# A change to a kernel

A Trainium2 kernel in raw Bass. Each change is traced through the code before it is run; then its result is given, and at the end why.

## The inputs

From the reference program:

~~~python
D_MODEL = 1024
BATCH = 1
SEQ = 512
DEPTH = 2
GRID_W = 64
CTX_LEN = 256
EPS = 1e-6
ADA_SCALE = 0.5
HEAD_DIM = 128
BLOCK = 128
A_Q_HEADS = 8
A_KV_HEADS = 2
A_REP = A_Q_HEADS // A_KV_HEADS
WINDOW = 128
B_Q_HEADS = 8
B_KV_HEADS = 2
B_REP = B_Q_HEADS // B_KV_HEADS
ROPE_THETA = 10000.0
A_Q = A_Q_HEADS * HEAD_DIM
A_KV = A_KV_HEADS * HEAD_DIM
B_Q = B_Q_HEADS * HEAD_DIM
B_KV = B_KV_HEADS * HEAD_DIM
ATTN_SPLITS = [A_Q, A_KV, A_KV, A_Q, B_Q, B_KV, B_KV, B_Q]
ATTN_IN = sum(ATTN_SPLITS)
ATTN_WIDTH = A_Q + B_Q
D_INNER = 2 * D_MODEL
SSM_HEAD_DIM = 64
SSM_HEADS = D_INNER // SSM_HEAD_DIM
SSM_GROUPS = 8
D_STATE = 128
D_CONV = 3
SSM_CHUNK = 128
CONV_DIM = D_INNER + 2 * SSM_GROUPS * D_STATE
SSM_SPLITS = [D_INNER, CONV_DIM, 2 * SSM_HEADS]
SSM_IN = sum(SSM_SPLITS)
kernel_name = "hybrid_ctx_prefix_attn_ssd_backbone"
_drawn_inputs = setup_inputs
def setup_inputs(seed: int = 0) -> dict:
    key = jax.random.key(seed)
    ks = jax.random.split(key, 24)
    na = (DEPTH + 1) // 2
    ns = DEPTH // 2
    nrm = lambda k, shape, scale: jax.random.normal(k, shape, jnp.float32) * scale
    dt0 = jnp.exp(jax.random.uniform(ks[16], (ns, 2, SSM_HEADS), jnp.float32, math.log(1e-3), math.log(1e-1)))
    return {
        "x": nrm(ks[0], (BATCH, SEQ, D_MODEL), 1.0),
        "c": nrm(ks[1], (BATCH, D_MODEL), 1.0),
        "ctx": nrm(ks[2], (BATCH, CTX_LEN, D_MODEL), 1.0),
        "c_ctx": nrm(ks[3], (D_MODEL,), 1.0),
        "w_ada": nrm(ks[4], (DEPTH, D_MODEL, 3 * D_MODEL), ADA_SCALE * D_MODEL ** -0.5),
        "b_ada": nrm(ks[5], (DEPTH, 3 * D_MODEL), 0.01),
        "norm_pre": 1.0 + nrm(ks[6], (DEPTH, D_MODEL), 0.05),
        "norm_post": 1.0 + nrm(ks[7], (DEPTH, D_MODEL), 0.05),
        "attn_w_in": nrm(ks[8], (na, D_MODEL, ATTN_IN), D_MODEL ** -0.5),
        "attn_w_out": nrm(ks[9], (na, ATTN_WIDTH, D_MODEL), ATTN_WIDTH ** -0.5),
        "attn_sink": nrm(ks[10], (na, A_Q_HEADS), 0.5),
        "attn_q_norm": 1.0 + nrm(ks[11], (na, HEAD_DIM), 0.05),
        "attn_k_norm": 1.0 + nrm(ks[12], (na, HEAD_DIM), 0.05),
        "ssm_w_in": nrm(ks[13], (ns, D_MODEL, SSM_IN), D_MODEL ** -0.5),
        "ssm_conv_w": nrm(ks[14], (ns, D_CONV, CONV_DIM), D_CONV ** -0.5),
        "ssm_conv_b": nrm(ks[15], (ns, CONV_DIM), 0.01),
        "ssm_dt_bias": dt0 + jnp.log(-jnp.expm1(-dt0)),
        "ssm_a_log": jnp.log(jax.random.uniform(ks[17], (ns, 2, SSM_HEADS), jnp.float32, 1.0, 16.0)),
        "ssm_d": 1.0 + nrm(ks[18], (ns, SSM_HEADS), 0.1),
        "ssm_norm": 1.0 + nrm(ks[19], (ns, D_INNER), 0.05),
        "ssm_w_out": nrm(ks[20], (ns, D_INNER, D_MODEL), D_INNER ** -0.5),
    }
def setup_inputs(seed=0):
    import zlib
    import numpy as np
    out = dict(_drawn_inputs(seed))
    spreads = {}
    factors = {'b_ada': 2.812,
     'norm_post': 2.793,
     'attn_sink': 8.0,
     'attn_q_norm': 8.0,
     'attn_k_norm': 8.0,
     'ssm_conv_b': 8.0,
     'ssm_d': 4.044,
     'ssm_norm': 4.054}
    for name, (base, spread) in spreads.items():
        noise = np.random.default_rng([zlib.crc32(name.encode()), seed]).standard_normal(out[name].shape)
        drawn = base * np.exp(spread * noise) if base else spread * noise
        out[name] = __import__('jax').numpy.asarray(drawn.astype(out[name].dtype))
    for name, factor in factors.items():
        out[name] = (out[name] * factor).astype(out[name].dtype)
    return out
~~~

## The kernel

This version passes the check below. Parts that the changes do not touch are left out, as marked.

~~~python
import concourse.bass as bass
from concourse import mybir
from contextlib import ExitStack
P = 128
D_MODEL, SEQ, CTX = 1024, 512, 256
TOK = CTX + SEQ
TT = TOK // P
CT = CTX // P
KT = D_MODEL // P
EPS = 1e-6
HEADS = 16
GROUPS = 4
SCALE = P ** -0.5
NR = 4
ADA = 3 * KT
ADA_EARLY = 2 * KT
MASKED = -float(2 ** 100)
SSM_GROUPS = 8
# ... lines 19 to 24 left out
def column_places():
    at, where = 0, {}
    for name, n in (("b_ada", 2 * ADA), ("pre", 2 * KT), ("post", 2 * KT), ("conv_w", 3 * 32), ("conv_b", 32),
                    ("ssm_norm", 16), ("q_norm", 1), ("k_norm", 1)):
        where[name] = (at, at + n)
        at += n
    return where, at
# ... lines 32 to 38 left out
def build(nc, io):
    f32, f32r = mybir.dt.float32, mybir.dt.float32r
    ALU, ACT, AX = mybir.AluOpType, mybir.ActivationFunctionType, mybir.AxisListType
    PE_, V_, A_, G_ = nc.tensor, nc.vector, nc.scalar, nc.gpsimd
    ds = bass.ds
    keep = ExitStack()
    def sbuf(stack, name, shape, dt=f32):
        return stack.enter_context(nc.sbuf_tensor(name, shape, dt))
    def psum(name, shape):
        return keep.enter_context(nc.psum_tensor(name, shape, f32))
    def sem(name):
        return keep.enter_context(nc.semaphore(name))
    def f(ap):
        return ap.bitcast(f32)
    wraw = sbuf(keep, "wraw", [P, NR, KT, P])
# ... lines 54 to 66 stand in the diff
    rstd = sbuf(keep, "rstd", [P, 4, 8])
    half = sbuf(keep, "half", [P, 8])
    nothing = sbuf(keep, "nothing", [P, 1])
    gcolx = sbuf(keep, "gcolx", [P, 2, KT, 2])
    psL = [psum("psL0", [P, 512]), psum("psL1", [P, 512])]
    psC = psum("psC", [P, 512])
    psS = psum("psS", [P, 1024])
    psT = psum("psT", [P, 1024])
# ... lines 75 to 86 stand in the diff
        costab = sbuf(s, "costab", [P, SEQ])
        sintab = sbuf(s, "sintab", [P, SEQ])
        maskr = sbuf(s, "maskr", [P, 2, P], f32r)
        Khi = sbuf(s, "Khi", [P, GROUPS, TOK], f32r)
        Klo = sbuf(s, "Klo", [P, GROUPS, TOK], f32r)
# ... lines 92 to 114 left out
    ph.close()
    ph = ExitStack()
    X1 = sbuf(ph, "X1", [P, TT, D_MODEL])
    with ExitStack() as s:
        Yhi = sbuf(s, "Yhi", [P, HEADS, TOK], f32r)
        Ylo = sbuf(s, "Ylo", [P, HEADS, TOK], f32r)
        Yraw = sbuf(s, "Yraw", [P, 2, TOK])
        Yo = sbuf(s, "Yo", [P, TT, D_MODEL])
        grow = sbuf(s, "grow", [P, 2, D_MODEL])
        dg = sbuf(s, "dg", [P, KT, P])
        junk1 = sbuf(s, "junk1", [P, 512])
    h1hi = sbuf(ph, "h1hi", [P, KT, TOK], f32r)
    h1lo = sbuf(ph, "h1lo", [P, KT, TOK], f32r)
    with ExitStack() as s:
        XN = sbuf(s, "XN", [P, TT, D_MODEL])
        HS1 = sbuf(s, "HS1", [P, 2, TOK])
        junk2 = sbuf(s, "junk2", [P, D_MODEL])
# ... lines 132 to 134 left out
    at = 0
    for name, n in (("U", 3 * TOK + SEQ), ("sz", LT * GW), ("E", DIRS * GH * P), ("y1", 2 * GW), ("y2", GW),
                    ("y3", GW), ("yg", GW)):
        places[name] = x1flat[:, at:at + n]
        at += n
# ... lines 140 to 183 left out
    ph.close()
    ph = ExitStack()
    X2 = sbuf(ph, "X2", [P, TT, D_MODEL])
    with ExitStack() as s:
        Y1hi = sbuf(s, "Y1hi", [P, HEADS, SEQ], f32r)
        Y1lo = sbuf(s, "Y1lo", [P, HEADS, SEQ], f32r)
        Y1raw = sbuf(s, "Y1raw", [P, 2, SEQ])
        Yo1 = sbuf(s, "Yo1", [P, LT, D_MODEL])
        grow1 = sbuf(s, "grow1", [P, D_MODEL])
        junk3 = sbuf(s, "junk3", [P, 512])
        dg1 = sbuf(s, "dg1", [P, KT, P])
    s_small = sem("small_loaded")
    s_x = [sem(f"x_loaded{t}") for t in range(TT)]
    s_w = [sem(f"raw_weights_loaded{i}") for i in range(NR)]
    s_const = sem("constants_made")
    s_whi, s_wlo, s_wused = sem("weight_hi"), sem("weight_lo"), sem("weight_used")
    s_ada = sem("modulation_tile_done")
    s_c = sem("silu_c_step")
# ... lines 202 to 216 left out
    s_adal = sem("late_modulation_columns")
# ... lines 218 to 222 left out
    s_xr = sem("x_reloaded")
# ... lines 224 to 228 left out
    NW_KV = 2 * GROUPS
    W_HEAD0 = NW_KV
    W_OUT0 = NW_KV + 2 * HEADS
    USES_ADA = ADA_EARLY // NR
    USES_HEAD0 = USES_ADA + NW_KV // NR
    USES_OUT0 = USES_HEAD0 + HEADS
    LATE_PER = 2 * GROUPS
# ... lines 236 to 238 left out
    W_OUT1 = W_SSM + 4 + 6 * SSM_GROUPS - 4
    USES_SSM = USES_OUT0 + 2 * KT // NR
    TRI_STEPS = 11
    Q_OUT1 = W_OUT1 - W_SSM
    USES_OUT1 = USES_SSM + Q_OUT1 // 3
# ... lines 244 to 250 stand in the diff
    s_x1s = sem("x1_stored")
    s_dt, s_dtp, s_rows1, s_tri = sem("dt_step"), sem("dt_projected"), sem("rows_loaded"), sem("triangles")
    s_aa, s_cum = sem("a_split"), sem("running_sums")
    s_pc, s_pl = sem("tile_ctx_projected"), sem("tile_lat_projected")
    s_cmc, s_cml = sem("conv_mid_ctx"), sem("conv_mid_lat")
# ... lines 256 to 280 left out
        return gtap[:, j, i:i + 1]
    def ssm_w(q):
        return W_SSM + q
    def bcast2(ap, n):
        return ap.unsqueeze(2).broadcast_to([P, n, 2])
# ... lines 286 to 299 stand in the diff
        sp.dma_start(sintab[:], io["sin"]).then_inc(s_tab, 16)
# ... lines 301 to 307 stand in the diff
        def head_loads(j, first):
            for c in range(2):
                sp.wait_ge(s_wlo, 5 + c if first else W_HEAD0 + 2 * (j - 1) + c + 1)
                sp.dma_start(wraw[:, c], io["w_in"][NW_KV + 2 * j + c]).then_inc(s_w[c], 16)
            for c in range(2):
# ... lines 313 to 319 stand in the diff
            sp.wait_ge(s_yst, 16 * j + STORED)
            sp.dma_start(io["y_spill"][j], Yst[:, par, :]).then_inc(s_yst, 16)
        head_loads(0, True)
        head_loads(1, False)
        with sp.Fori(0, (HEADS - 2) // 2) as i:
            for e in range(2):
                head_loads(2 * i + 2 + e, False)
                y_store(2 * i + e, e)
        for c in range(NR):
# ... lines 329 to 335 stand in the diff
        y_store(HEADS - 1, 1)
        sp.wait_ge(s_pv, 3 * HEADS)
        sp.wait_ge(s_y, 3 * HEADS)
        for t in range(TT):
            sp.dma_start(X1[:, t, :], io["xc"][t]).then_inc(s_xr, 16)
        for c in range(NR, 2 * KT):
            sp.wait_ge(s_wlo, W_OUT0 + c - NR + 1)
            sp.dma_start(wraw[:, c % NR], io["w_out0"][c]).then_inc(s_w[c % NR], 16)
        sp.wait_ge(s_wlo, W_OUT0 + 2 * KT)
        sp.dma_start(wraw[:, NR - 1, :, 0:2 * SSM_HEADS], io["w_dt"]).then_inc(s_w[NR - 1], 16)
        def tile_load(q, q3):
            sp.wait_ge(s_wlo, W_SSM + q - 2 if not (isinstance(q, int) and q < 3) else W_OUT0 + 2 * KT - 3 + q)
            sp.dma_start(wraw[:, q3], io["w_ssm"][q]).then_inc(s_w[q3], 16)
# ... lines 349 to 351 left out
        for t in range(LT):
            sp.dma_start(io["x1_spill"][t], X1[:, CT + t, :]).then_inc(s_x1s, 16)
        tile_load(2, 2)
        sp.wait_ge(s_hl, KT + KT)
        sp.dma_start(rows1[:], io["rows"][8:NROWS].partition_broadcast(P)).then_inc(s_rows1, 16)
# ... lines 357 to 360 left out
        def y1_store(g):
            sp.wait_ge(s_yte, LT * (g + 1))
            sp.wait_ge(s_y1st, 16 * g + 16)
            sp.dma_start(io["y1_spill"][g], YT[:]).then_inc(s_y1st, 16)
# ... lines 365 to 370 left out
        def out1_load(c):
            if c < NR - 1:
                sp.wait_ge(s_wlo, W_OUT1 - 2 + c)
            elif c == NR - 1:
                sp.wait_ge(s_wlo, W_DT + 1)
            else:
                sp.wait_ge(s_wlo, W_OUT1 + c - NR + 1)
            sp.dma_start(wraw[:, c % NR], io["w_out1"][c]).then_inc(s_w[c % NR], 16)
        for c in range(NR):
# ... lines 380 to 382 left out
        for t in range(LT):
            sp.dma_start(X2[:, t, :], io["x1_spill"][t]).then_inc(s_x2, 16)
        for c in range(NR, 2 * KT):
            out1_load(c)
        for t in range(LT):
            sp.wait_ge(s_res, 2 * TT + 2 * t + 2)
            sp.dma_start(io["out"][t], X2[:, t, :]).then_inc(s_out, 16)
# ... lines 390 to 398 left out
    def due(s, light, heavy):
        for hs in range(GROUPS):
            if s == hs * BLOCKS + (heavy if hs == GROUPS - 1 else light):
# ... lines 402 to 415 left out
    def free_hi_lo(eng, w, par, tile):
        if isinstance(w, int) and w < 2:
            return
        if isinstance(w, int) and W_DT + 2 > w >= W_OUT0 + 2:
            out_chunk_done(eng, w - 2 - W_OUT0)
        else:
            eng.wait_ge((s_ql, s_gl)[par], tile)
    @block.scalar
    def _(act):
        def weight_hi(tile, par, slot, use):
            w = 2 * tile + par
# ... lines 427 to 434 stand in the diff
                act.wait_ge(s_ssq, t)
            A_.activation(junk0[:], X0[:, t, :], ACT.Square, accum_out=ssq[:, 0, t:t + 1]).then_inc(s_ssq, 1)
        act.wait_ge(s_rstd, 1)
        for t in range(TT):
            A_.activation(X0[:, t, :], X0[:, t, :], ACT.Copy, scale=rstd[:, 0, t:t + 1]).then_inc(s_xn, 1)
        act.wait_ge(s_gain, 1)
        for k in range(KT):
# ... lines 442 to 444 left out
            ps = (psS, psT)[k % 2]
            A_.activation(HS0[:, k % 2, 0:CTX], ps[:, 0:CTX], ACT.Identity, bias=mod[:, k, 1:2],
                          scale=gain[:, 0, k, 1:2])
            A_.activation(HS0[:, k % 2, CTX:TOK], ps[:, CTX:TOK], ACT.Identity, bias=mod[:, k, 0:1],
                          scale=gain[:, 0, k, 0:1]).then_inc(s_hs, 1)
        def q_ctx(e, norm, scale):
            act.wait_ge(s_qc, e + 1)
            if not (isinstance(e, int) and e == 0):
# ... lines 453 to 455 left out
            A_.activation(QR[:, 0:CTX], psC[:, 0:CTX], ACT.Identity, scale=scale).then_inc(s_qcev, 1)
        def q_lat(e, norm, scale):
# ... lines 458 to 460 left out
            A_.activation(QR[:, CTX:TOK], psL[0][:, :], ACT.Identity, scale=scale).then_inc(s_qlev, 1)
# ... lines 462 to 464 left out
        def gate_ctx(e):
            act.wait_ge(s_gc, e + 1)
            A_.activation(TH[:, 0:CTX], psC[:, 0:CTX], ACT.Tanh, scale=0.5).then_inc(s_thc, 1)
        def gate_lat(e):
            act.wait_ge(s_gl, e + 1)
            A_.activation(TH[:, CTX:TOK], psL[1][:, :], ACT.Tanh, scale=0.5).then_inc(s_thl, 1)
        act.wait_ge(s_hl, KT)
        for w in range(2):
            weight_hi(0, w, w, USES_ADA + 1)
        for g in range(GROUPS):
            norm = g >= 2
# ... lines 476 to 489 stand in the diff
            if norm:
                act.wait_ge(s_kn, g - 1)
            else:
                act.wait_ge(s_rope, g + 1)
# ... lines 494 to 499 left out
        for c in range(2):
            weight_hi(W_HEAD0 // 2 + 1, c, c, USES_HEAD0 + 2)
        def attention(r, last):
            for s in range(SLOTS + 3):
                n = SLOTS * r + s
                if (hs := due(s, 6, 8)) is not None and not (last and hs == GROUPS - 1):
                    gate_lat(GROUPS + GROUPS * r + hs + 1)
                if s < SLOTS:
                    hs, b = s // BLOCKS, s % BLOCKS
# ... lines 509 to 513 left out
                    A_.activation(PR[:, s % 2, a:TOK], psS[:, a:TOK], ACT.Exp, bias=nmax[:, s % 2:s % 2 + 1],
                                  scale=SCALE if banded else rq[:, hs % 2, b:b + 1],
                                  accum_out=esum[:, s % 2:s % 2 + 1]).then_inc(s_ex, 1)
# ... lines 517 to 519 left out
                if 1 <= s <= SLOTS:
                    pb = (s - 1) % BLOCKS
                    lo, hi, a = window(pb, (s - 1) // BLOCKS < 2)
# ... lines 523 to 525 left out
                    A_.activation(PThi[:, a // P:TT, (pb % 2) * P:(pb % 2 + 1) * P],
                                  psT[:, a:TOK].rearrange("p (t q) -> p t q", q=P), ACT.Copy).then_inc(s_pth, 1)
# ... lines 528 to 533 left out
                if (hs := due(s, 4, 5)) is not None and not (last and hs == GROUPS - 1):
                    gate_ctx(GROUPS + GROUPS * r + hs + 1)
                    q_hi(GROUPS + GROUPS * r + hs + 1, (hs + 1) % 2)
                    weight_hi(W_HEAD0 // 2 + GROUPS * r + hs + 2, 0, 0, USES_HEAD0 + GROUPS * r + hs + 3)
                if (hs := due(s, 7, 8)) is not None and not (last and hs == GROUPS - 1):
                    weight_hi(W_HEAD0 // 2 + GROUPS * r + hs + 2, 1, 1, USES_HEAD0 + GROUPS * r + hs + 3)
        with act.Fori(0, HEADS // GROUPS - 1) as r:
            attention(r, False)
        attention(HEADS // GROUPS - 1, True)
        def y_load(k):
# ... lines 544 to 546 left out
            act.dma_start(Yraw[:, k % 2, :], io["y_spill"][k]).then_inc(s_yld[k % 2], 16)
        act.wait_ge(s_y, PAIRS * HEADS)
        act.wait_ge(s_yst, 16 * HEADS + STORED)
        y_load(0)
        y_load(1)
        for nh in range(2):
            for c in range(KT):
                w = W_OUT0 + nh * KT + c
                if w >= W_OUT0 + 2:
                    weight_hi(w // 2, w % 2, (w - W_OUT0) % NR, USES_OUT0 + (w - W_OUT0) // NR + 1)
# ... lines 557 to 562 left out
                if nh == 0 and c in (5, 7):
                    v = (c - 5) // 2
                    act.wait_ge(s_gr4, KT * (v + 1))
                    A_.activation(grow[:, v, :], psT[:, :], ACT.Copy).then_inc(s_gre, 1)
            for t in range(TT):
# ... lines 568 to 570 left out
                A_.activation(junk1[:], Yo[:, t, nh * 512:(nh + 1) * 512], ACT.Square, accum_out=ssq[:, 1 + nh, t:t + 1]).then_inc(s_sq2, 1)
        for t in range(TT):
# ... lines 573 to 575 left out
            A_.activation(junk2[:], X1[:, t, :], ACT.Square, accum_out=ssq[:, 0, t:t + 1]).then_inc(s_ssq, 1)
        act.wait_ge(s_rstd, 3)
        act.wait_ge(s_gain, 2)
        for t in range(TT):
            A_.activation(XN[:, t, :], X1[:, t, :], ACT.Copy, scale=rstd[:, 2, t:t + 1]).then_inc(s_xn, 1)
        for k in range(KT):
# ... lines 582 to 585 left out
            A_.activation(HS1[:, k % 2, 0:CTX], ps[:, 0:CTX], ACT.Identity, bias=mod[:, ADA + k, 1:2],
                          scale=gain[:, 1, k, 1:2])
            A_.activation(HS1[:, k % 2, CTX:TOK], ps[:, CTX:TOK], ACT.Identity, bias=mod[:, ADA + k, 0:1],
                          scale=gain[:, 1, k, 0:1]).then_inc(s_hs, 1)
        H2_ = 2 * SSM_HEADS
        def ssm_hi(q, q3, q2):
            act.wait_ge(s_w[q3], 16 * (USES_SSM + 1) + 16 * q)
            A_.activation(whi[:, q2], wraw[:, q3], ACT.Copy).then_inc(s_whi, 1)
        act.wait_ge(s_w[NR - 1], 16 * (USES_SSM + 1))
        out_chunk_done(act, 2 * KT - 2)
        A_.activation(whi[:, 0, :, 0:H2_], wraw[:, NR - 1, :, 0:H2_], ACT.Copy).then_inc(s_whi, 1)
# ... lines 597 to 618 left out
        def conv_ctx(g, i):
            act.wait_ge(s_pc, 3 * g + i + 1)
            A_.activation(U[i][:, 0:CTX], psC[:, 0:CTX], ACT.Identity, bias=tap(3, i),
                          scale=tap(1, i)).then_inc(s_cmc, 1)
        def conv_lat(g, i):
            act.wait_ge(s_pl, 4 * g + i + 1)
            A_.activation(lat(U[i], i), psL[i % 2][:, :], ACT.Identity, bias=tap(3, i),
                          scale=tap(1, i)).then_inc(s_cml, 1)
        def conv_tanh(g, i, first=False):
# ... lines 628 to 631 left out
            A_.activation(CTH[:, 0:SEQ if i == 3 else TOK], U[i], ACT.Tanh).then_inc(s_cth, 1)
# ... lines 633 to 646 left out
        def squares(g, c):
            act.wait_ge(s_yg, LT * g + c + 1)
            A_.activation(y1[:, 0:GW], yg, ACT.Square, accum_out=yss[:, 0:1]).then_inc(s_yq, 1)
        def y_norm(g, c):
            act.wait_ge(s_yr, LT * g + c + 1)
            A_.activation(ynm[:], yg, ACT.Copy, scale=yrs[:, 0:1]).then_inc(s_yn, 1)
        def y_out(g, c):
# ... lines 654 to 657 left out
            for i in range(2):
                last = A_.activation(YT[:, i, c * P:(c + 1) * P], psV[:, i * P:(i + 1) * P], ACT.Copy,
                                     scale=gnorm[:, i:i + 1])
# ... lines 661 to 670 left out
        def ssd(g, last):
# ... lines 672 to 685 left out
            A_.activation(thz[:], psS[:, :], ACT.Tanh, scale=0.5).then_inc(s_tz, 1)
            if not last:
                ssm_hi(2 * g + 2, 1, 0)
            else:
                for c in range(2):
                    act.wait_ge(s_w[c], 16 * (USES_OUT1 + 1))
                    A_.activation(whi[:, (W_OUT1 + c) % 2], wraw[:, c], ACT.Copy).then_inc(s_whi, 1)
# ... lines 693 to 742 left out
        def y1_load(k):
            if k >= 2:
                act.wait_ge(s_yl, HEADS + k - 1)
            act.wait_ge(s_y1st, 16 * (k // 2 + 1) + 16)
            act.dma_start(Y1raw[:, k % 2, :], io["y1_spill"][k // 2, :, k % 2, :]).then_inc(s_y1ld[k % 2], 16)
# ... lines 748 to 750 left out
        for nh in range(2):
            for c in range(KT):
                i = nh * KT + c
                if i >= 2:
                    act.wait_ge(s_w[i % NR], 16 * ((USES_OUT1 if i % NR < 3 else USES_SSM + 1) + i // NR + 1))
                    out1_chunk_done(act, i - 2)
                    A_.activation(whi[:, (W_OUT1 + i) % 2], wraw[:, i % NR], ACT.Copy).then_inc(s_whi, 1)
                if nh == 0:
                    for k in (2 * c, 2 * c + 1):
                        act.wait_ge(s_y1ld[k % 2], 16 * (k // 2 + 1))
                        A_.activation(Y1hi[:, k, :], Y1raw[:, k % 2, :], ACT.Copy).then_inc(s_yh, 1)
                        if 1 <= k < HEADS - 1:
                            y1_load(k + 1)
                if nh == 0 and c == 5:
                    act.wait_ge(s_gr1, KT)
                    A_.activation(grow1[:], psT[:, :], ACT.Copy).then_inc(s_gre1, 1)
            for t in range(LT):
                act.wait_ge(s_yo, 2 * TT + nh * LT + t + 1)
                if nh or t:
                    act.wait_ge(s_sq2, 2 * TT + nh * LT + t)
                A_.activation(junk3[:], Yo1[:, t, nh * 512:(nh + 1) * 512], ACT.Square,
                              accum_out=ssq[:, 1 + nh, t:t + 1]).then_inc(s_sq2, 1)
# ... lines 773 to 785 stand in the diff
                                ALU.add, ALU.mult).then_inc(s_gain, 1)
        for k in range(KT):
            dve.wait_ge(s_hs, k + 1)
            V_.tensor_copy(hhi[:, k, :], HS0[:, k % 2, :]).then_inc(s_hh, 1)
            dve.wait_ge(s_hh, k + 1)
            V_.tensor_tensor(hlo[:, k, :], HS0[:, k % 2, :], f(hhi[:, k, :]), ALU.subtract).then_inc(s_hl, 1)
        H2 = P // 2
        def rope(e):
# ... lines 794 to 800 left out
            V_.tensor_tensor(x, T1[:], T2[:], ALU.add).then_inc(s_rope, 1)
        def variance(u, factor=1.0):
            dve.wait_ge(s_nq, u + 1)
            V_.tensor_scalar(vq[:], psV[:, 0:TT], factor / P, factor * EPS, ALU.mult,
                             ALU.add).then_inc(s_vq, 1)
        def gate(e, par, part):
            if part == 0:
                dve.wait_ge(s_thc, e + 1)
                V_.scalar_tensor_tensor(SG[:, par, 0:CTX], TH[:, 0:CTX], 1.0, psC[:, 0:CTX], ALU.add,
                                        ALU.mult).then_inc(s_sgc, 1)
            else:
                dve.wait_ge(s_thl, e + 1)
                V_.scalar_tensor_tensor(SG[:, par, CTX:TOK], TH[:, CTX:TOK], 1.0, psL[1][:, :], ALU.add,
# ... lines 814 to 816 left out
        for g in range(GROUPS):
# ... lines 818 to 826 left out
            V_.tensor_tensor(Vlo[:, :, vals], psT[:, 0:TOK].rearrange("p (t d) -> p t d", t=TT),
                             f(Vhi[:, :, vals]), ALU.subtract).then_inc(s_vlo, 1)
            if g >= 2:
                dve.wait_ge(s_rkb, g - 1)
                dve.wait_ge(s_rope, g + 1)
                V_.tensor_tensor(QR[:], QR[:], psT[:, 0:TOK], ALU.mult).then_inc(s_kn, 1)
# ... lines 833 to 837 left out
        def attention(r, last):
            for s in range(SLOTS + 3):
                n = SLOTS * r + s
# ... lines 841 to 846 left out
                if s < SLOTS:
                    hs, b = s // BLOCKS, s % BLOCKS
# ... lines 849 to 861 left out
                if s < SLOTS:
                    hs, b = s // BLOCKS, s % BLOCKS
                    if hs < 2:
                        dve.wait_ge(s_es, 2 * BLOCKS * r + s + 1)
                        dve.wait_ge(s_ex, n + 1)
                        V_.tensor_tensor(eall[:, p], esum[:, p], esink[:, p], ALU.add).then_inc(s_ea, 1)
                        dve.wait_ge(s_ea, 2 * BLOCKS * r + s + 1)
                        V_.reciprocal(rinv[:, p], eall[:, p]).then_inc(s_ri, 1)
                    else:
                        dve.wait_ge(s_ex, n + 1)
                        V_.reciprocal(rinv[:, p], esum[:, p]).then_inc(s_ri, 1)
# ... lines 873 to 878 stand in the diff
                    pb = (s - 1) % BLOCKS
                    lo, hi, a = window(pb, (s - 1) // BLOCKS < 2)
                    q = slice((pb % 2) * P, (pb % 2 + 1) * P)
                    dve.wait_ge(s_pth, n)
                    V_.tensor_tensor(PTlo[:, a // P:TT, q], psT[:, a:TOK].rearrange("p (t q) -> p t q", q=P),
                                     f(PThi[:, a // P:TT, q]), ALU.subtract).then_inc(s_ptl, 1)
                if s >= 3 and s % 2:
                    pair = (s - 3) // 2
                    hs, q = pair // PAIRS, pair % PAIRS
                    dve.wait_ge(s_pv, PAIRS * GROUPS * r + pair + 1)
                    if q == 0:
                        dve.wait_ge(s_yst, 16 * (GROUPS * r + hs + 1))
                    V_.tensor_tensor(Yst[:, hs % 2, q * 2 * P:(q + 1) * 2 * P], psV[:, 0:2 * P],
                                     SG[:, hs % 2, q * 2 * P:(q + 1) * 2 * P], ALU.mult).then_inc(s_y, 1)
# ... lines 893 to 901 stand in the diff
            attention(r, False)
        attention(HEADS // GROUPS - 1, True)
        def gate_columns(layer):
            V_.tensor_tensor(gcolx[:, layer], mod[:, layer * ADA + 2 * KT:layer * ADA + 3 * KT, :],
                             bcast2(col("post", layer * KT, KT), KT), ALU.mult).then_inc(s_gate, 1)
# ... lines 907 to 913 left out
        dve.wait_ge(s_adal, HEADS // GROUPS)
        gate_columns(0)
        dve.wait_ge(s_gate, 1)
        for k in range(HEADS):
# ... lines 918 to 926 left out
        V_.tensor_tensor(ssq[:, 3, 0:TT], ssq[:, 1, 0:TT], ssq[:, 2, 0:TT], ALU.add).then_inc(s_var, 1)
        dve.wait_ge(s_var, 2)
        V_.tensor_scalar(vvar[:, 1, 0:TT], ssq[:, 3, 0:TT], 1.0 / D_MODEL, EPS, ALU.mult, ALU.add).then_inc(s_var, 1)
# ... lines 930 to 932 left out
        for t in range(TT):
# ... lines 934 to 938 left out
            V_.tensor_tensor(X1[:, t, :], X1[:, t, :], Yo[:, t, :], ALU.add).then_inc(s_res, 1)
        dve.wait_ge(s_ssq, TT + TT)
        V_.tensor_scalar(vvar[:, 2, 0:TT], ssq[:, 0, 0:TT], 1.0 / D_MODEL, EPS, ALU.mult, ALU.add).then_inc(s_var, 1)
        V_.scalar_tensor_tensor(gain[:, 1], mod[:, ADA + KT:ADA + 2 * KT, :], 1.0, bcast2(col("pre", KT, KT), KT),
                                ALU.add, ALU.mult).then_inc(s_gain, 1)
# ... lines 944 to 958 left out
        V_.tensor_tensor(dt_x, psL[0][:, 0:TT * H2_].rearrange("p (t h) -> p t h", t=TT), rows_b(rows1[:, H2_:2 * H2_]),
                         ALU.add).then_inc(s_dt, 1)
# ... lines 961 to 963 left out
        V_.tensor_scalar(dt_u, dt_e, 1.0, None, ALU.add).then_inc(s_dt, 1)
        dve.wait_ge(s_dt, 5)
        V_.scalar_tensor_tensor(dt_e, dt_u, -1.0, dt_e, ALU.add, ALU.subtract).then_inc(s_ny, 1)
# ... lines 967 to 972 left out
        V_.scalar_tensor_tensor(dt_x, dt_x, 0.0, dt_l, ALU.max, ALU.add).then_inc(s_ny, 1)
# ... lines 974 to 991 left out
        def outer_taps(g, i, u, ps, n, mid, step, done, k):
            dve.wait_ge(mid, k + 1)
            V_.scalar_tensor_tensor(u[:, 1:n], ps[:, 0:n - 1], tap(0, i), u[:, 1:n], ALU.mult, ALU.add).then_inc(step, 1)
            dve.wait_ge(step, k + 1)
            V_.scalar_tensor_tensor(u[:, 0:n - 1], ps[:, 1:n], tap(2, i), u[:, 0:n - 1], ALU.mult,
                                    ALU.add).then_inc(done, 1)
# ... lines 998 to 1001 left out
        def silu(g, i):
            dve.wait_ge(s_cth, 4 * g + i + 1)
            V_.scalar_tensor_tensor(U[i], CTH[:, 0:SEQ if i == 3 else TOK], 1.0, U[i], ALU.add, ALU.mult).then_inc(s_u, 1)
        def group_taps(g):
            at = convh[:].rearrange("p (j b g) -> p j b g", j=4, b=4)
            V_.tensor_copy(gtap[:, :, 0:2], convh[:].rearrange("p (j b) -> p j b", j=4)[:, :, ds(2 * g, 2)])
            V_.tensor_copy(gtap[:, :, 2:4], at[:, :, 2:4, ds(g, 1)].rearrange("p j b g -> p j (b g)")).then_inc(s_nh, 1)
# ... lines 1009 to 1015 left out
        def variance1(g, c):
            dve.wait_ge(s_yq, LT * g + c + 1)
            V_.tensor_scalar(yvv[:, 0:1], yss[:, 0:1], 0.25 / GW, EPS, ALU.mult, ALU.add).then_inc(s_yv, 1)
# ... lines 1019 to 1023 left out
        def ssd(g, last):
# ... lines 1025 to 1034 left out
            V_.tensor_tensor(btlo[:], psT[:, 0:TOK].rearrange("p (t d) -> p t d", t=TT), f(bthi[:]), ALU.subtract).then_inc(s_btl, 1)
# ... lines 1036 to 1038 left out
            V_.scalar_tensor_tensor(sz, thz[:], 1.0, psS[:, :], ALU.add, ALU.mult).then_inc(s_sz, 1)
            dve.wait_ge(s_gp, g + 1)
            for i in range(STEPS):
# ... lines 1042 to 1057 left out
                else:
                    if i > 1:
                        dve.wait_ge(s_Hl, LT * g + i - 1)
                    V_.tensor_tensor(hcur[:], hdec[:], ybank[0], ALU.add).then_inc(s_hc, 1)
# ... lines 1062 to 1064 left out
            for c in range(LT):
                n = LT * g + c
                dve.wait_ge(s_ed, n + 1)
                V_.tensor_tensor(Wm[:], E[:, 0:GH * P], E[:, GH * P:2 * GH * P], ALU.add).then_inc(s_wm, 1)
# ... lines 1069 to 1082 left out
                V_.tensor_tensor(y2, ybank[1][:, P:P + GW], xD[:], ALU.add).then_inc(s_y2, 1)
# ... lines 1084 to 1087 left out
                V_.tensor_tensor(y3, y1[:, 0:GW], y1[:, GW:2 * GW], ALU.add).then_inc(s_y3, 1)
                dve.wait_ge(s_y3, n + 1)
                V_.tensor_tensor(y2, y2, y3, ALU.add).then_inc(s_yy, 1)
# ... lines 1091 to 1101 left out
        for k in range(HEADS):
            dve.wait_ge(s_yh, HEADS + k + 1)
# ... lines 1104 to 1112 left out
        V_.tensor_tensor(ssq[:, 3, 0:LT], ssq[:, 1, 0:LT], ssq[:, 2, 0:LT], ALU.add).then_inc(s_var, 1)
        dve.wait_ge(s_var, 5)
        V_.tensor_scalar(vvar[:, 3, 0:LT], ssq[:, 3, 0:LT], 1.0 / D_MODEL, EPS, ALU.mult, ALU.add).then_inc(s_var, 1)
# ... lines 1116 to 1119 left out
        for t in range(LT):
# ... lines 1121 to 1123 left out
            V_.tensor_tensor(X2[:, t, :], X2[:, t, :], Yo1[:, t, :], ALU.add).then_inc(s_res, 1)
    @block.gpsimd
    def _(pool):
# ... lines 1127 to 1137 left out
        def weight_lo(w, par, slot):
            pool.wait_ge(s_whi, w + 1)
            G_.tensor_tensor(wlo[:, par], wraw[:, slot], f(whi[:, par]), ALU.subtract).then_inc(s_wlo, 1)
# ... lines 1141 to 1274 left out
        for c in range(2, 2 * KT):
            weight_lo(W_OUT1 + c, (W_OUT1 + c) % 2, c % NR)
        pool.wait_ge(s_var, 6)
        inv_sqrt(rstd[:, 3, 0:LT], vvar[:, 3, 0:LT], LT, s_rstd)
    @block.tensor
    def _(pe):
        def mm3(out, a_hi, a_lo, b_hi, b_lo, start, stop):
# ... lines 1282 to 1296 stand in the diff
            ps = (psS, psT)[k % 2]
            if k >= 2:
                pe.wait_ge(s_hs, k - 1)
            for t in range(TT):
                last = PE_.transpose(ps[:, t * P:(t + 1) * P], X0[:, t, k * P:(k + 1) * P], ident[:])
            last.then_inc(s_xt, 1)
        def project(e, kind, part, k0, k1, w, done):
# ... lines 1304 to 1306 left out
            for i in range(k0, k1):
# ... lines 1308 to 1310 left out
                last = PE_.matmul(out, a, b, start=i == 0, stop=i == 3 * KT - 1, skip_group_check=True)
                if i == 3 * KT - 1:
                    last.then_inc(done, 1)
        def ctx_bank_free(e, kind):
            if kind == 0:
                if isinstance(e, int) and e <= GROUPS:
# ... lines 1317 to 1322 left out
        def lat_bank_free(e, kind):
            if kind == 0:
                if not (isinstance(e, int) and e == 0):
                    pe.wait_ge(s_qlev, e)
            elif isinstance(e, int) and e <= GROUPS:
# ... lines 1328 to 1340 left out
        def square_sums(u, e, pairs=None):
            pe.wait_ge(s_qlev, e + 1)
            if not (isinstance(u, int) and u == 0):
# ... lines 1344 to 1346 left out
            for t in range(TT):
                last = PE_.matmul(psV[:, t:t + 1], SQ[:, t * P:(t + 1) * P], ones[:, 0:1],
                                  start=True, stop=True, skip_group_check=True)
            last.then_inc(s_nq, 1)
        def finish_kv(g):
# ... lines 1352 to 1358 left out
            for t in range(TT):
                last = PE_.transpose(psT[:, t * P:(t + 1) * P], TH[:, t * P:(t + 1) * P], ident[:])
            last.then_inc(s_vt, 1)
            if g >= 2:
                pe.wait_ge(s_dgk, g - 1)
                pe.wait_ge(s_vlo, g + 1)
                for t in range(TT):
                    last = PE_.matmul(psT[:, t * P:(t + 1) * P], ones[:], dgk[:, t, :], start=True, stop=True,
                                      skip_group_check=True)
# ... lines 1368 to 1374 left out
        def scores(r, s):
            n = SLOTS * r + s
            hs, b = s // BLOCKS, s % BLOCKS
# ... lines 1378 to 1384 left out
            if hi > lo:
# ... lines 1386 to 1388 left out
                if banded and i >= 1:
                    PE_.matmul(psS[:, a:a + P], identr[:], maskr[:, 0, :], start=False, stop=i == LT - 1,
                               skip_group_check=True)
                if banded and i < LT - 1:
                    PE_.matmul(psS[:, SEQ - P:SEQ], identr[:], maskr[:, 1, :], start=False, stop=True,
                               skip_group_check=True)
            mm3(psS[:, SEQ:TOK], qh, ql, Khi[:, hs, 0:CTX], Klo[:, hs, 0:CTX], True, True).then_inc(s_sc, 1)
        def transposes(r, s):
            n = SLOTS * r + s
            lo, hi, a = window(s % BLOCKS, s // BLOCKS < 2)
# ... lines 1399 to 1409 stand in the diff
        def values(r, pair):
            hs, q = pair // PAIRS, pair % PAIRS
            p = PAIRS * GROUPS * r + pair
            pe.wait_ge(s_ptl, 2 * p + 2)
            if pair:
# ... lines 1415 to 1418 left out
            if q:
                b = 2 * q
                (lo0, hi0, a0), (lo1, hi1, a1) = window(b, hs < 2), window(b + 1, hs < 2)
                slot = lambda kt, lo, a: a // P + kt - lo
                for kt in range(min(lo0, lo1), max(hi0, hi1)):
                    in0, in1 = lo0 <= kt < hi0, lo1 <= kt < hi1
                    if in0 and in1 and slot(kt, lo0, a0) == slot(kt, lo1, a1):
                        todo.append((CT + kt, slot(kt, lo0, a0), 0, 2))
                    else:
                        if in0:
                            todo.append((CT + kt, slot(kt, lo0, a0), 0, 1))
                        if in1:
                            todo.append((CT + kt, slot(kt, lo1, a1), 1, 2))
            for i, (kt, sl, x0, x1) in enumerate(todo):
                x = slice(x0 * P, x1 * P)
                last = mm3(psV[:, x0 * P:x1 * P], Vhi[:, kt, hs * P:(hs + 1) * P],
# ... lines 1435 to 1437 left out
        def next_part(r, s, h, last):
            hs = min(s // BLOCKS, GROUPS - 1)
# ... lines 1440 to 1442 left out
            at = 2 * (s - hs * BLOCKS) + h
            if hs < GROUPS - 1:
                i0, i1 = 8 * at, 8 * at + 8
            else:
                i0, i1 = (6 * at, 6 * at + 6) if at < 12 else (72 + 12 * ((at - 12) // 2), 72 + 12 * ((at - 12) // 2) + 12)
                if at >= 12 and h == 1:
                    return
            kind, part, i0 = i0 // 48, i0 // 24 % 2, i0 % 24
            i1 = i0 + (8 if hs < GROUPS - 1 else 6 if at < 12 else 12)
# ... lines 1452 to 1457 left out
        def attention(r, last):
            for s in range(SLOTS + 2):
                hs, b = s // BLOCKS, s % BLOCKS
                if s < SLOTS:
                    scores(r, s)
                if s >= 3 and s % 2 and s < SLOTS:
                    values(r, (s - 3) // 2)
                next_part(r, s, 0, last)
                if 1 <= s <= SLOTS:
# ... lines 1467 to 1470 left out
                if s == SLOTS + 1:
                    values(r, PAIRS * GROUPS - 1)
        with pe.Fori(0, HEADS // GROUPS - 1) as r:
            attention(r, False)
        attention(HEADS // GROUPS - 1, True)
        for nh in range(2):
            for c in range(KT):
                w = W_OUT0 + nh * KT + c
                tile_ready(w)
                for kk in range(2):
# ... lines 1481 to 1485 left out
                    for t in range(TT):
                        if k == 0:
                            if nh == 0 and t == 0:
                                pe.wait_ge(s_y, PAIRS * HEADS)
                                pe.wait_ge(s_ptl, BLOCKS * HEADS)
# ... lines 1491 to 1532 left out
        PE_.matmul(psS[:, 0:TT * H2_], onesr[:], ahi[:].rearrange("p t h -> p (t h)"), start=True, stop=False,
                   skip_group_check=True)
        PE_.matmul(psS[:, 0:TT * H2_], onesr[:], alo[:].rearrange("p t h -> p (t h)"), start=False, stop=True,
                   skip_group_check=True).then_inc(s_cum, 1)
# ... lines 1537 to 1563 left out
        def ssd(g, last_group):
# ... lines 1565 to 1572 left out
            def z(half, cs):
                for c in cs:
                    q = slice((CT + c) * P, (CT + c + 1) * P)
                    for kk in range(KT // 2):
                        k = half * KT // 2 + kk
                        slot = (1, 0)[half]
# ... lines 1579 to 1669 left out
        for nh in range(2):
            for c in range(KT):
                i = nh * KT + c
                tile_ready(W_OUT1 + i)
                for kk in range(2):
# ... lines 1675 to 1678 left out
                    if nh == 0:
                        pe.wait_ge(s_yl, HEADS + k + 1)
                    for t in range(LT):
# ... lines 1682 to 1684 left out
                        last = mm3(tok_bank[t], Y1hi[:, k, q], Y1lo[:, k, q], wh, wl, k == 0, k == HEADS - 1)
                        if k == HEADS - 1:
# ... lines 1687 to 1689 left out
                if nh == 0 and c == 4:
                    for k in range(KT):
                        pe.wait_ge(s_dg1, k + 1)
                        PE_.matmul(psT[:, k * P:(k + 1) * P], ones[:], dg1[:, k, :], start=True, stop=True,
                                   skip_group_check=True).then_inc(s_gr1, 1)
def kernel(**inputs):
    import numpy as np
    import concourse.bacc as bacc
    from concourse.bass_utils import run_bass_kernel_spmd as run
    a = {k: np.asarray(v) for k, v in inputs.items()}
    f32 = mybir.dt.float32
    def tiles(w, columns):
        w = w[:, columns].reshape(KT, P, -1, P)
        return np.ascontiguousarray(w.transpose(2, 1, 0, 3))
    def colvec(v):
        return v.reshape(-1, P).T
    def out_chunks(w):
        w = w.reshape(-1, 2, P, 2, 512)
        return np.ascontiguousarray(w.transpose(3, 0, 2, 1, 4).reshape(-1, P, KT, P))
    split = np.concatenate([np.arange(0, P, 2), np.arange(1, P, 2)])
    off = dict(zip(("qa", "ka", "va", "ga", "qb", "kb", "vb", "gb"), (0, 1024, 1280, 1536, 2560, 3584, 3840, 4096)))
    order, rows_out, sinks = [], [], []
    for g in range(GROUPS):
        t = "ab"[g // 2]
        order += [off["k" + t] + (g % 2) * P + split, off["v" + t] + (g % 2) * P + np.arange(P)]
    for r in range(HEADS // GROUPS):
        for g in range(GROUPS):
            t, h = "ab"[g // 2], (g % 2) * GROUPS + r
            order += [off["q" + t] + h * P + split, off["g" + t] + h * P + np.arange(P)]
            rows_out.append((g // 2) * 1024 + h * P + np.arange(P))
            if g < 2:
                sinks.append(h)
    order, rows_out = np.concatenate(order), np.concatenate(rows_out)
    inv = 1.0 / (np.float32(10000.0) ** (np.arange(32, dtype=np.float32) / np.float32(32)))
    row = np.repeat(np.arange(SEQ // 64), 64).astype(np.float32)
    colp = np.tile(np.arange(64), SEQ // 64).astype(np.float32)
    ang = np.concatenate([row[:, None] * inv, colp[:, None] * inv], -1).astype(np.float32).T
    cos, sin = np.cos(ang).astype(np.float32), np.sin(ang).astype(np.float32)
    cw = a["ssm_conv_w"][0]
    columns = [colvec(a["b_ada"].reshape(-1)), colvec(a["norm_pre"].reshape(-1)), colvec(a["norm_post"].reshape(-1)),
               colvec(cw.reshape(-1)), colvec(a["ssm_conv_b"][0]), colvec(a["ssm_norm"][0]),
               a["attn_q_norm"][0][split][:, None], a["attn_k_norm"][0][split][:, None]]
    wi = a["ssm_w_in"][0]
    ssm = []
    for g in range(SSM_GROUPS):
        x = [tiles(wi, 2048 + 256 * g + np.arange(256)), tiles(wi, 4096 + P * g + np.arange(P)),
# ... lines 1736 to 1745 stand in the diff
        "w_ada": ada[0][None, :ADA_EARLY],
        "w_ada_late": np.concatenate([ada[0][ADA_EARLY:], ada[1]]),
        "w_in": tiles(a["attn_w_in"][0], order),
        "w_out0": out_chunks(a["attn_w_out"][0][rows_out]),
        "w_ssm": np.concatenate(ssm),
        "w_dt": wi[:, 6144:6208].reshape(KT, P, 64).transpose(1, 0, 2),
        "w_out1": out_chunks(a["ssm_w_out"][0]),
        "cos": np.concatenate([cos, cos]), "sin": np.concatenate([sin, -sin]),
    }
    arrays = {"in_" + k: np.ascontiguousarray(v) for k, v in arrays.items()}
    nc = bacc.Bacc("TRN2", target_bir_lowering=False, num_devices=1)
    io = {k[3:]: nc.dram_tensor(k, v.shape, f32, kind="ExternalInput").ap() for k, v in arrays.items()}
    io["out"] = nc.dram_tensor("out", (LT, P, D_MODEL), f32, kind="ExternalOutput").ap()
    io["y_spill"] = nc.dram_tensor("y_spill", (HEADS, P, TOK), f32, kind="Internal").ap()
    io["x1_spill"] = nc.dram_tensor("x1_spill", (LT, P, D_MODEL), f32, kind="Internal").ap()
    io["y1_spill"] = nc.dram_tensor("y1_spill", (SSM_GROUPS, P, 2, SEQ), f32, kind="Internal").ap()
    build(nc, io)
    r = run(nc, [arrays], core_ids=[0])
    return r.results[0]["out"].reshape(1, SEQ, D_MODEL)
~~~

## The check

Each version is built for the chip and then run in the instruction-level simulator with its race detector on. The run must end, and the outputs must be finite and agree with the reference within bounds. A version can fail by a data race, a semaphore race, a deadlock, NaN or inf, wrong values, a read of memory that it has not written, or a refusal by the build. The simulator fills memory that was never written with NaN and refuses most reads of bytes that still belong to an earlier tile. The race detector takes semaphore waits and drains, with what follows from them, as order. Queue order serves between TensorE's matmuls and transposes, except in the row-tile case below; on another engine it does not order a compute instruction's write after an earlier compute instruction's read, whatever the distance. It also counts as data races, when nothing orders them, two engines on one PSUM bank and 32-partition quadrant, reads included; two matmuls from different row tiles of one tiling mode into one bank and quadrant; and two Pool instructions in which different Q7 cores both read or both write the same 16 partitions, the cores being counted from each operand's start partition. A wait on an engine's compute instruction covers its earlier compute instructions. Most reads of SBUF or PSUM bytes last written under another tensor's name are refused, padding included.

## Change 1, to the kernel above

~~~diff
--- before.py
+++ after.py
@@ -54,13 +54,11 @@
     whi = sbuf(keep, "whi", [P, 2, KT, P], f32r)
     wlo = sbuf(keep, "wlo", [P, 2, KT, P], f32r)
     cols = sbuf(keep, "cols", [P, NCOLS])
-    cvec = sbuf(keep, "cvec", [P, KT, 2])
-    cth = sbuf(keep, "cth", [P, KT, 2])
-    csilu = sbuf(keep, "csilu", [P, KT, 2])
     ident = sbuf(keep, "ident", [P, P])
     identr = sbuf(keep, "identr", [P, P], f32r)
     ones = sbuf(keep, "ones", [P, P])
     mod = sbuf(keep, "mod", [P, 2 * ADA, 2])
+    modp = sbuf(keep, "modp", [P, ADA_EARLY, 2])
     gain = sbuf(keep, "gain", [P, 2, KT, 2])
     ssq = sbuf(keep, "ssq", [P, 4, 8])
     vvar = sbuf(keep, "vvar", [P, 4, 8])
@@ -75,12 +73,15 @@
     psV = psum("psV", [P, 512])
     tok_bank = [psL[0][:, :], psL[1][:, :], psC[:, :], psS[:, 0:512], psS[:, 512:1024], psV[:, :]]
     ph = ExitStack()
+    csilu = sbuf(ph, "csilu", [P, 2, D_MODEL])
+    product = sbuf(ph, "product", [P, D_MODEL])
     hhi = sbuf(ph, "hhi", [P, KT, TOK], f32r)
     hlo = sbuf(ph, "hlo", [P, KT, TOK], f32r)
     with ExitStack() as s:
         X0 = sbuf(s, "X0", [P, TT, D_MODEL])
         HS0 = sbuf(s, "HS0", [P, 2, TOK])
         junk0 = sbuf(s, "junk0", [P, D_MODEL])
+        cth = sbuf(s, "cth", [P, 2, D_MODEL])
     with ExitStack() as s:
         rowt = sbuf(s, "rowt", [P, 8])
         nsink = sbuf(s, "nsink", [P, 8])
@@ -244,7 +245,6 @@
     BLOCKS = TT
     PAIRS = TT // 2
     SLOTS = GROUPS * BLOCKS
-    LATEC = TOK
     def col(name, i=0, n=1):
         a = COLS[name][0] + i
         return cols[:, a:a + n]
@@ -286,14 +286,15 @@
     block = keep.enter_context(nc.Block())
     @block.sync
     def _(sp):
-        sp.dma_start(cvec[:], io["cvec"]).then_inc(s_small, 16)
+        for v in range(2):
+            sp.dma_start(csilu[:, v], io["cvec"][v].partition_broadcast(P)).then_inc(s_small, 16)
         sp.dma_start(cols[:], io["cols"]).then_inc(s_small, 16)
         for t in range(NR):
             sp.dma_start(wraw[:, t], io["w_ada"][0, t]).then_inc(s_w[t], 16)
         for t in range(TT):
             sp.dma_start(X0[:, t, :], io["xc"][t]).then_inc(s_x[t], 16)
         for t in range(NR, ADA_EARLY):
-            sp.wait_ge(s_ada, t - NR + 1)
+            sp.wait_ge(s_ada, 2 * (t - NR + 1))
             sp.dma_start(wraw[:, t % NR], io["w_ada"][0, t]).then_inc(s_w[t % NR], 16)
         sp.wait_ge(s_hl, KT)
         sp.dma_start(costab[:], io["cos"]).then_inc(s_tab, 16)
@@ -301,7 +302,7 @@
         sp.dma_start(rowt[:], io["rows"][ROWS["sink"][0]:ROWS["sink"][1]].partition_broadcast(P)).then_inc(s_tab, 16)
         for u in range(NW_KV):
             if u < NR:
-                sp.wait_ge(s_ada, ADA_EARLY - NR + u + 1)
+                sp.wait_ge(s_ada, 2 * (ADA_EARLY - NR + u + 1))
             else:
                 sp.wait_ge(s_wlo, u - NR + 1)
             sp.dma_start(wraw[:, u % NR], io["w_in"][u]).then_inc(s_w[u % NR], 16)
@@ -313,7 +314,7 @@
                 if first:
                     sp.wait_ge(s_wlo, 7 + c)
                 else:
-                    sp.wait_ge(s_ada, ADA_EARLY + 2 * (j - 1) + c + 1)
+                    sp.wait_ge(s_ada, 2 * (ADA_EARLY + 2 * (j - 1) + c + 1))
                 sp.dma_start(wraw[:, 2 + c], io["w_ada_late"][2 * j + c]).then_inc(s_w[2 + c], 16)
         def y_store(j, par):
             sp.wait_ge(s_y, 3 * j + 3)
@@ -329,7 +330,7 @@
             if c < 2:
                 sp.wait_ge(s_wlo, W_OUT0 - 2 + c + 1)
             else:
-                sp.wait_ge(s_ada, ADA_EARLY + 2 * HEADS - 2 + c - 1)
+                sp.wait_ge(s_ada, 2 * (ADA_EARLY + 2 * HEADS - 2 + c - 1))
             sp.dma_start(wraw[:, c], io["w_out0"][c]).then_inc(s_w[c], 16)
             if c == 1:
                 y_store(HEADS - 2, 0)
@@ -427,8 +428,8 @@
             act.wait_ge(s_w[slot], 16 * use)
             free_hi_lo(act, w, par, tile)
             A_.activation(whi[:, par], wraw[:, slot], ACT.Copy).then_inc(s_whi, 1)
-        act.wait_ge(s_small, 32)
-        A_.activation(cth[:], cvec[:], ACT.Tanh, scale=0.5).then_inc(s_c, 1)
+        act.wait_ge(s_small, 48)
+        A_.activation(cth[:], csilu[:], ACT.Tanh, scale=0.5).then_inc(s_c, 1)
         for t in range(TT):
             act.wait_ge(s_x[t], 16)
             if t:
@@ -476,14 +477,14 @@
             scale = col("k_norm") if norm else 1.0
             q_ctx(g, norm, scale)
             q_lat(g, norm, scale)
+            weight_hi(g + 1, 0, (2 * g + 2) % NR, USES_ADA + (2 * g + 2) // NR + 1)
             act.wait_ge(s_gc, g + 1)
             if g:
                 act.wait_ge(s_vt, g)
             A_.activation(TH[:, 0:CTX], psC[:, 0:CTX], ACT.Copy).then_inc(s_thc, 1)
             act.wait_ge(s_gl, g + 1)
             A_.activation(TH[:, CTX:TOK], psL[1][:, :], ACT.Copy).then_inc(s_thl, 1)
-            for w in (2 * g + 2, 2 * g + 3):
-                weight_hi(w // 2, w % 2, w % NR, USES_ADA + w // NR + 1)
+            weight_hi(g + 1, 1, (2 * g + 3) % NR, USES_ADA + (2 * g + 3) // NR + 1)
             act.wait_ge(s_vt, g + 1)
             A_.activation(Vhi[:, :, g * P:(g + 1) * P], psT[:, 0:TOK].rearrange("p (t d) -> p t d", t=TT),
                           ACT.Copy).then_inc(s_vhi, 1)
@@ -773,13 +774,22 @@
     @block.vector
     def _(dve):
         dve.wait_ge(s_c, 1)
-        V_.scalar_tensor_tensor(csilu[:], cth[:], 1.0, cvec[:], ALU.add, ALU.mult).then_inc(s_c, 1)
+        V_.scalar_tensor_tensor(csilu[:], cth[:], 1.0, csilu[:], ALU.add, ALU.mult).then_inc(s_c, 1)
+        def modulation(n, v, slot, tile):
+            if not (isinstance(n, int) and n == 0):
+                dve.wait_ge(s_ada, n)
+            V_.tensor_tensor_reduce(out=product[:], in0=wraw[:, slot].rearrange("p a b -> p (a b)"),
+                                    in1=csilu[:, v, :], scale=0.5, scalar=0.0, op0=ALU.mult, op1=ALU.add,
+                                    accum_out=modp[:, tile, v:v + 1]).then_inc(s_ada, 1)
         dve.wait_ge(s_c, 2)
-        V_.tensor_scalar(csilu[:], csilu[:], 0.5, None, ALU.mult).then_inc(s_c, 1)
+        for t in range(ADA_EARLY):
+            dve.wait_ge(s_w[t % NR], 16 * (t // NR + 1))
+            for v in range(2):
+                modulation(2 * t + v, v, t % NR, t)
         dve.wait_ge(s_ssq, TT)
         V_.tensor_scalar(vvar[:, 0, 0:TT], ssq[:, 0, 0:TT], 1.0 / D_MODEL, EPS, ALU.mult, ALU.add).then_inc(s_var, 1)
-        dve.wait_ge(s_ada, ADA_EARLY)
-        V_.tensor_tensor(mod[:, 0:ADA_EARLY, :], psV[:, 0:2 * ADA_EARLY].rearrange("p (t v) -> p t v", v=2),
+        dve.wait_ge(s_ada, 2 * ADA_EARLY)
+        V_.tensor_tensor(mod[:, 0:ADA_EARLY, :], modp[:],
                          bcast2(col("b_ada", 0, ADA_EARLY), ADA_EARLY), ALU.add).then_inc(s_mod, 1)
         dve.wait_ge(s_mod, 1)
         V_.scalar_tensor_tensor(gain[:, 0], mod[:, KT:2 * KT, :], 1.0, bcast2(col("pre", 0, KT), KT),
@@ -873,6 +883,11 @@
                     dve.wait_ge(s_ri, n + 1)
                     V_.tensor_scalar(PR[:, s % 2, a:TOK], PR[:, s % 2, a:TOK], rinv[:, p], 0.5, ALU.mult,
                                      ALU.mult).then_inc(s_pn, 1)
+                if s < SLOTS and s % BLOCKS < 4:
+                    hs, i = s // BLOCKS, s % BLOCKS
+                    if i % 2 == 0:
+                        dve.wait_ge(s_w[2 + i // 2], 16 * (USES_HEAD0 + 1) + 16 * (GROUPS * r + hs))
+                    modulation(2 * ADA_EARLY + 2 * LATE_PER * r + 4 * hs + i, i % 2, 2 + i // 2, 2 * hs + i // 2)
                 if not skip(hs := due(s, 4, 5)):
                     rope(tile(hs))
                 if 1 <= s <= SLOTS:
@@ -893,9 +908,9 @@
                 if not skip(hs := due(s, 4, 5)) and (hs + 1) % GROUPS >= 2:
                     variance(2 * r + hs + 1, P)
                 if s == SLOTS + 1:
-                    dve.wait_ge(s_ada, ADA_EARLY + LATE_PER * (r + 1))
+                    dve.wait_ge(s_ada, 2 * ADA_EARLY + 2 * LATE_PER * (r + 1))
                     V_.tensor_tensor(mod[:, ds(LATE_PER * r + ADA_EARLY, LATE_PER), :],
-                                     psT[:, LATEC:LATEC + 2 * LATE_PER].rearrange("p (t v) -> p t v", v=2),
+                                     modp[:, 0:LATE_PER, :],
                                      bcast2(cols[:, ds(LATE_PER * r + ADA_EARLY + COLS["b_ada"][0], LATE_PER)], LATE_PER),
                                      ALU.add).then_inc(s_adal, 1)
         with dve.Fori(0, HEADS // GROUPS - 1) as r:
@@ -1282,15 +1297,6 @@
             PE_.matmul(out, a_hi, b_hi, start=start, stop=False, skip_group_check=True)
             PE_.matmul(out, a_hi, b_lo, start=False, stop=False, skip_group_check=True)
             return PE_.matmul(out, a_lo, b_hi, start=False, stop=stop, skip_group_check=True)
-        def modulation(slot, out):
-            for k in range(KT):
-                last = PE_.matmul(out, wraw[:, slot, k, :], csilu[:, k, :], start=k == 0, stop=k == KT - 1,
-                                  skip_group_check=True)
-            last.then_inc(s_ada, 1)
-        pe.wait_ge(s_c, 3)
-        for t in range(ADA_EARLY):
-            pe.wait_ge(s_w[t % NR], 16 * (t // NR + 1))
-            modulation(t % NR, psV[:, 2 * t:2 * t + 2])
         pe.wait_ge(s_const, 4)
         pe.wait_ge(s_xn, TT)
         for k in range(KT):
@@ -1399,11 +1405,6 @@
             pe.wait_ge(s_pn, n + 1)
             if s:
                 pe.wait_ge(s_ptl, n)
-            if s % BLOCKS in (0, 3):
-                c = s % BLOCKS // 3
-                pe.wait_ge(s_w[2 + c], 16 * (USES_HEAD0 + 1) + 16 * (GROUPS * r + s // BLOCKS))
-                at = LATEC + 2 * (2 * (s // BLOCKS) + c)
-                modulation(2 + c, psT[:, at:at + 2])
             for t in range(a // P, TT):
                 last = PE_.transpose(psT[:, t * P:(t + 1) * P], PR[:, s % 2, t * P:(t + 1) * P], ident[:])
             last.then_inc(s_pt, 1)
@@ -1736,10 +1737,10 @@
              tiles(wi, 5120 + P * g + np.arange(P))]
         z = wi[:, 256 * g:256 * g + 256].reshape(2, 4, P, 256).transpose(0, 2, 1, 3).reshape(2, P, KT, P)
         ssm += x + [z]
-    ada = [tiles(a["w_ada"][l], np.arange(3 * D_MODEL)) for l in range(2)]
+    ada = [a["w_ada"][l].T.reshape(-1, P, KT, P) for l in range(2)]
     arrays = {
         "xc": np.concatenate([a["ctx"][0], a["x"][0]]).reshape(TT, P, D_MODEL),
-        "cvec": np.stack([colvec(a["c"][0]), colvec(a["c_ctx"])], -1),
+        "cvec": np.stack([a["c"][0], a["c_ctx"]]),
         "cols": np.concatenate(columns, 1),
         "rows": np.concatenate([a["attn_sink"][0][sinks], a["ssm_a_log"][0].reshape(-1),
                                 a["ssm_dt_bias"][0].reshape(-1), a["ssm_d"][0]]),
~~~

### Trace

1. Hunks in order.
 - Buffers: `cvec`, `cth` and `csilu` (64 B each) leave `keep`; `modp` [P,16,2] (128 B) enters it.
 - `ph` gains `csilu` [P,2,1024] (8 KiB) and `product` (4 KiB) ahead of `hhi`. The X0 scope gains `cth` (8 KiB). `LATEC` goes.
 - SP: two broadcast `cvec` loads, and every `s_ada` threshold doubled.
 - ACT: `s_small` 48, `cth` from `csilu`, and `weight_hi(g + 1, 0, ...)` moved ahead of the gate waits.
 - DVE: `modulation` by `tensor_tensor_reduce`, early and late; both `mod` adds read `modp`.
 - PE: both modulation blocks go, with their `s_c` and `s_w` waits and the columns in psV and psT.
 - Host: `w_ada` transposed, `cvec` as two rows.

2. Space. `keep` shrinks by 64 B; phase 0's attention scope grows by about 12 KiB. That scope's list is cut (lines 92 to 114), so its total cannot be formed. The X0 scope takes 24+6+4+8 = 42 KiB; `costab`, `sintab`, `maskr`, `Khi` and `Klo` alone give the attention scope 29 KiB, and the V, P and Q buffers follow. The larger `cth` is thus unlikely to set the peak. Space stays an open risk.

3. Host layout against the arithmetic. `a["w_ada"][l].T.reshape(-1, P, KT, P)` has shape (24,128,8,128): partition p of tile t is output column 128t+p, and (a b) is the input dimension in natural order. `csilu[:, v]` holds the natural-order row on every partition. After `(cth + 1) * csilu`, `scale=0.5` gives silu, and the sum along the free dimension is the projection. v=0 is c and v=1 is c_ctx, the order of the old stack. `w_ada_late` has 8+24 = 32 tiles, two per head. The values agree.

4. Start-up. Three loads raise `s_small` to 48, and ACT waits for all 48 before Tanh, so no partial count passes. ACT raises `s_c` to 1; DVE rewrites `csilu` in place after that and waits `s_c` 2 before reading it. The in-place write follows ACT's read by `s_c`. `cols` is also landed by then. The waiter on `s_c` 3 was the removed PE line.

5. Operands. `in0` is 1024 contiguous fp32 elements of `wraw`, `in1` 1024 of `csilu`, `out` 1024 of `product`, and the accumulator one column of `modp`. All are in SBUF and start at partition 0, so the different-quadrant hazard that the Trainium skill describes under VectorE does not arise. PSUM is no longer involved.

6. Early counts. t=0: n=0 and 1; slot 0 needs `s_w[0]` 16. t=4: SP waits 2*(4-4+1)=2, both reads of slot 0 for tile 0; DVE waits `s_w[0]` 32. t=15: n=30, 31, slot 3, `s_w[3]` 64. The add waits 32. For `w_in`, u=0 waits 2*13=26, both uses of tile 12; u=3 waits 32. Each modulation waits `s_ada` n, so rewriting `product` follows completion of the previous instruction. This closes by the counts.

7. Late counts. Head j=4r+hs uses n = 32+16r+4hs+i = 32+4j+i. At j=0 this is 32 to 35; j=5 gives 52 to 55; j=15 gives 92 to 95, so the total is 96. Slot 2 needs 16*(6+1)+16j, matching four early uses, two KV uses and j+1 late loads. SP overwrites at j after 32+4(j-1)+2c+2, both v of tile c of head j-1. The output chunks wait 94 (c=2) and 96 (c=3). Column 2hs+i//2 runs 0 to 7, and the add at s=25 waits 32+16(r+1): 48 for r=0, 96 for r=3. All agree.

8. Is `modp` overwritten while the add of the previous r reads it? The modulation's own `s_ada` wait names an instruction older than that add, and VectorE queue order does not order a write after a read here. But at s=0 of the next r, `dve.wait_ge(s_ri, n + 1)` stands before the modulation, with the reciprocal of that same slot incrementing `s_ri`. That reciprocal is queued after the add, so waiting on it covers the add. For the early add, the same wait at r=0 serves. Closed by `s_ri`.

9. Could the late path deadlock? SP is in order: for head j it loads two `w_in` tiles, then waits for head j-1's modulations (slots 1 and 3), then stores y(j-2) and issues loads(j+1). ACT needs loads(j+1) at slot 4 of head j-1 (slot 5 for the heavy head). DVE's modulation at slot 3 needs ACT's Exp of slot 3, which precedes that `weight_hi` in ACT's program. y(j-2) needs the pair that DVE finishes at slot 1 of head j-1, earlier still. At the start, loads(1) waits for head 0's modulations, while head 1's conversion precedes attention on ACT and needs only `w_in` tiles loaded before that wait. No cycle.

10. ACT's moved `weight_hi`. For par 0, `free_hi_lo` waits `s_ql` g+1, which `q_lat(g)` already needs. g=0: w=2, slot 2, use 5, loaded after `s_ada` 30. g=1: w=4, slot 0, use 6, loaded after `s_wlo` 1. g=3: w=8, slot 0, use 7, the first head load, after `s_wlo` 5. Par 1 stays behind `s_gl`. The order of `s_whi` remains 2g+2, 2g+3, which Pool's `weight_lo` expects.

11. Removed PE work. psV now first receives the variance sums, and psT loses the extra columns; nothing printed reads either place for modulation any more. The projections wait on the hi/lo split semaphores, not on the removed `s_w` waits.

12. Overlays. `X1` (24 KiB) now covers `csilu`, `product` and the start of `hhi`. SP waits `s_pv` 48 and `s_y` 48 first. The last modulation is at s=21 and the last `s_y` at s=25, so that wait covers it; `hhi` is read by PE before the last values. `Yhi` and `Yraw` follow `s_y` 48 and all y stores on ACT.
 `cth` ends with DVE's read, long before `s_hl`. Which attention buffer lies over its 8 KiB, and which lies under `dg` after the 12 KiB shift, is in lines left out; `dg`'s waits are also left out. Only a buffer still read by the last y store would matter there. No printed line shows such a conflict.

13. Weighing. Operands, values, counts, slot reuse and the wait graph all close. The riskiest new access is the late write of `modp` after the previous round's add reads it, closed by `dve.wait_ge(s_ri, n + 1)`; next is `X1` over `csilu` and `product`, closed by `sp.wait_ge(s_y, 3 * HEADS)`. What remains is unprinted: the space total and the shifted overlays. The forecast is that the version passes.

Verdict before the run: it passes the check (chance of passing: 77 in 100).

### Result

The version passed the check.

## Why change 1 passed

A near version failed with a data race:

~~~text
RaceCondition: Single-core race (core 0)
WRITE(X1) without proper synchronization with prior op READ(modp) which is DVE instruction #937, but this WRITE is only synchronized with DVE instructions through #936. The current op is SDMA packets on HWDGE queue of SP (qSPDynamicHW) engines 0,1,2,3,4,5,6,7,8,9,10,11,12,13,14,15 (#123 on engine 0).
Prior Instruction I-3181 : DVE TensorTensor wait:S[modulation_tile_done]>=96 out=[dt.float32@mod_set+80:[[96, 128], [1, 16]]] in=[dt.float32@modp_set:[[32, 128], [1, 16]], dt.float32@cols_set+40:[[226, 128], [1, 8], [0, 2]]] op=AluOpType.add  update:S[late_modulation_columns]++1
[cut]
~~~

From that version to this one:

~~~diff
--- before.py
+++ after.py
@@ -59,4 +59,5 @@
     ones = sbuf(keep, "ones", [P, P])
     mod = sbuf(keep, "mod", [P, 2 * ADA, 2])
+    modp = sbuf(keep, "modp", [P, ADA_EARLY, 2])
     gain = sbuf(keep, "gain", [P, 2, KT, 2])
     ssq = sbuf(keep, "ssq", [P, 4, 8])
@@ -75,5 +76,4 @@
     csilu = sbuf(ph, "csilu", [P, 2, D_MODEL])
     product = sbuf(ph, "product", [P, D_MODEL])
-    modp = sbuf(ph, "modp", [P, ADA_EARLY, 2])
     hhi = sbuf(ph, "hhi", [P, KT, TOK], f32r)
     hlo = sbuf(ph, "hlo", [P, KT, TOK], f32r)
~~~

`modp` must outlive the last multiply of the attention phase. In its final trip, at `s == SLOTS + 1`, DVE issues the product that raises `s_y` to 48 and only then the add that reads `modp[:, 0:LATE_PER, :]`. SP reloads `X1` after `sp.wait_ge(s_pv, 3 * HEADS)` and `sp.wait_ge(s_y, 3 * HEADS)`. Those waits cover the last multiply but not the add queued behind it.

In the near version `modp` stood in `ph` after `csilu` (8 KiB) and `product` (4 KiB), so it began 12 KiB into the space that the 24 KiB `X1` takes after `ph.close()`. The message names that pair: the DMA into X1 against I-3181, DVE #937, which waits `modulation_tile_done` >= 96. The write was ordered only through #936, likely the last `s_y` multiply.

Here `modp = sbuf(keep, "modp", [P, ADA_EARLY, 2])` puts those bytes where no later phase allocates. `csilu` and `product` may stay in `ph`, because their last use, the modulation at s=21, precedes the last `s_y` increment.

The deciding rule, from the task's check, is that a wait on an engine's compute instruction covers its earlier compute instructions; nothing there covers a later one.

On a chip. No chip run of this version is shown, and a pass in the simulator leaves that open.

The trace in hindsight. The forecast was right. Step 12 came nearest: "The last modulation is at s=21 and the last `s_y` at s=25, so that wait covers it" holds for `csilu` and `product`. It did not ask what reads `modp` after that increment, nor say that `keep` is what spares the last add; step 1 only recorded the placement. Step 8's `s_ri` wait orders the next round's write, not the `X1` load, so it does not close the near version's race. Step 2's total and step 12's shifted overlays rested on left-out lines; the pass settles both for the build and the simulator, and step 9's deadlock doubt too.

To carry over. When a change puts a buffer in a phase's stack whose bytes a later DMA load reuses, find the buffer's last reader or writer on each engine and check that the load's semaphore waits, with what follows from them, cover those instructions; otherwise, for example, add such a wait or keep the buffer outside the reused space.
